# A change to a kernel

A Trainium2 kernel in raw Bass. Each change is traced through the code before it is run; then its result is given, and at the end why.

## The inputs

From the reference program:

~~~python
D_MODEL = 1024
BATCH = 1
SEQ = 512
DEPTH = 2
N_MIXERS = 2
N_RWKV = (DEPTH + 1) // 2
N_CONV = DEPTH // 2
RWKV_HEAD = 64
RWKV_HEADS = D_MODEL // RWKV_HEAD
D_DECAY_LORA = 64
D_AAA_LORA = 64
D_GATE_LORA = 128
N_LERP = 6
LNX_EPS = RWKV_HEAD * 1e-5
CONV_WIDTH = 31
CONV_LN_EPS = 1e-5
N_GROUPS = 4
EXPERTS_PER_GROUP = 8
N_EXPERTS = N_GROUPS * EXPERTS_PER_GROUP
TOP_K = 2
D_EXPERT = D_MODEL // 4
RMS_EPS = 1e-6
kernel_name = "hybrid_rwkv7_conformer_hmoe"
_drawn_inputs = setup_inputs
def setup_inputs(seed: int = 0) -> dict:
    key = jax.random.key(seed)
    ks = iter(jax.random.split(key, 64))
    D, f = D_MODEL, jnp.float32
    def nrm(shape, scale):
        return jax.random.normal(next(ks), shape, f) * scale
    def unif(shape, lo, hi):
        return jax.random.uniform(next(ks), shape, f, lo, hi)
    n_idx = jnp.arange(D, dtype=f) / (D - 1)
    w0_base = -7.0 + 5.0 * n_idx ** 0.9 + 0.5
    inp = {}
    inp["x"] = nrm((BATCH, SEQ, D), 1.0)
    inp["norm1_g"] = 1.0 + nrm((DEPTH, D), 0.02)
    inp["norm2_g"] = 1.0 + nrm((DEPTH, D), 0.02)
    inp["final_g"] = 1.0 + nrm((D,), 0.02)
    R = N_RWKV
    inp["rwkv_mu"] = unif((R, N_LERP, D), 0.0, 1.0)
    inp["rwkv_w_rkv"] = nrm((R, 3, D, D), D ** -0.5)
    inp["rwkv_w0"] = w0_base[None] + nrm((R, D), 0.1)
    inp["rwkv_w1"] = nrm((R, D, D_DECAY_LORA), D ** -0.5)
    inp["rwkv_w2"] = nrm((R, D_DECAY_LORA, D), 0.1 * D_DECAY_LORA ** -0.5)
    inp["rwkv_a0"] = nrm((R, D), 0.1)
    inp["rwkv_a1"] = nrm((R, D, D_AAA_LORA), D ** -0.5)
    inp["rwkv_a2"] = nrm((R, D_AAA_LORA, D), 0.1 * D_AAA_LORA ** -0.5)
    inp["rwkv_g1"] = nrm((R, D, D_GATE_LORA), D ** -0.5)
    inp["rwkv_g2"] = nrm((R, D_GATE_LORA, D), D_GATE_LORA ** -0.5)
    inp["rwkv_k_k"] = 0.85 + nrm((R, D), 0.02)
    inp["rwkv_k_a"] = 1.0 + nrm((R, D), 0.02)
    inp["rwkv_r_k"] = -0.04 + nrm((R, RWKV_HEADS, RWKV_HEAD), 0.02)
    inp["rwkv_ln_g"] = 1.0 + nrm((R, D), 0.02)
    inp["rwkv_ln_b"] = nrm((R, D), 0.02)
    inp["rwkv_w_o"] = nrm((R, D, D), D ** -0.5)
    Cn = N_CONV
    inp["conv_w_pw1"] = nrm((Cn, D, 2 * D), D ** -0.5)
    inp["conv_b_pw1"] = nrm((Cn, 2 * D), 0.02)
    inp["conv_w_dw"] = nrm((Cn, CONV_WIDTH, D), CONV_WIDTH ** -0.5)
    inp["conv_b_dw"] = nrm((Cn, D), 0.02)
    inp["conv_ln_g"] = 1.0 + nrm((Cn, D), 0.02)
    inp["conv_ln_b"] = nrm((Cn, D), 0.02)
    inp["conv_w_pw2"] = nrm((Cn, D, D), D ** -0.5)
    inp["conv_b_pw2"] = nrm((Cn, D), 0.02)
    inp["moe_w_group"] = nrm((DEPTH, D, N_GROUPS), D ** -0.5)
    inp["moe_b_group"] = nrm((DEPTH, N_GROUPS), 0.01)
    inp["moe_w_expert"] = nrm((DEPTH, D, N_EXPERTS), D ** -0.5)
    inp["moe_b_expert"] = nrm((DEPTH, N_EXPERTS), 0.01)
    inp["moe_w_gate"] = nrm((DEPTH, N_EXPERTS, D, D_EXPERT), D ** -0.5)
    inp["moe_w_up"] = nrm((DEPTH, N_EXPERTS, D, D_EXPERT), D ** -0.5)
    inp["moe_w_down"] = nrm((DEPTH, N_EXPERTS, D_EXPERT, D), D_EXPERT ** -0.5)
    return inp
def setup_inputs(seed=0):
    import zlib
    import numpy as np
    out = dict(_drawn_inputs(seed))
    spreads = {}
    factors = {'final_g': 3.004,
     'rwkv_w1': 3.97,
     'rwkv_w2': 3.971,
     'conv_b_pw1': 2.74,
     'conv_ln_b': 2.846,
     'conv_b_pw2': 3.231,
     'moe_b_expert': 2.922}
    for name, (base, spread) in spreads.items():
        noise = np.random.default_rng([zlib.crc32(name.encode()), seed]).standard_normal(out[name].shape)
        drawn = base * np.exp(spread * noise) if base else spread * noise
        out[name] = __import__('jax').numpy.asarray(drawn.astype(out[name].dtype))
    for name, factor in factors.items():
        out[name] = (out[name] * factor).astype(out[name].dtype)
    return out
~~~

## The kernel

This version passes the check below. Parts that the changes do not touch are left out, as marked.

~~~python
import numpy as np
import concourse.bass as bass
from concourse import mybir
from contextlib import ExitStack
D = 1024
T = 512
DEPTH = 2
P = 128
TT = T // P
C = D // P
N_EXP = 32
N_GRP = 4
# ... lines 13 to 20 stand in the diff
LN_EPS = 1e-5
class Arena:
    def __init__(self, tensor, start=0):
        self.tensor, self.at = tensor, start
    def take(self, *shape, parts=P):
        n = 1
        for s in shape:
            n *= s
        v = self.tensor[0:parts, self.at:self.at + n]
        self.at += n
        assert self.at <= self.tensor.shape[1], (self.at, self.tensor.shape)
        if len(shape) == 2:
            v = v.rearrange("p (a b) -> p a b", b=shape[1])
        if len(shape) == 3:
            v = v.rearrange("p (a b c) -> p a b c", b=shape[1], c=shape[2])
        return v
class Steps:
    def __init__(self, sem, n=0):
        self.sem, self.n = sem, n
# ... lines 40 to 45 left out
        self.made, self.sem, self.at, self.per_trip = made, sem, at, per_trip
    def by(self, trip):
        return self.per_trip * trip + self.at
# ... lines 49 to 55 left out
class Turn:
    def __init__(self, sem, before):
        self.sem, self.before = sem, before
    def by(self, n):
        return self.before + n
def bass_hybrid_rwkv7_conformer_hmoe(nc, a, out):
    fp32 = mybir.dt.float32
    bf16 = mybir.dt.bfloat16
    u32 = mybir.dt.uint32
    i32 = mybir.dt.int32
# ... lines 66 to 69 left out
    with ctx:
        def sb(name, shape, dt=fp32):
            return ctx.enter_context(nc.sbuf_tensor(name, shape, dt))
        def sem(name):
            return ctx.enter_context(nc.semaphore(name))
        h = sb("h", [P, TT, D])
        ident = sb("ident", [P, P])
# ... lines 77 to 86 left out
        big = sb("big", [P, 43980])
        TAPS = a["conv_w_dw"].shape[1]
        conv_w1 = sb("conv_w1", [P, 2 * C * 2 * P])
# ... lines 90 to 92 left out
        bank = [psum[:, i * 512:(i + 1) * 512] for i in range(8)]
# ... lines 94 to 96 left out
        rows = [nc.dram_tensor(f"rows{i}", [T, D], fp32, kind="Internal").ap() for i in range(DEPTH)]
        wg_rows = a["moe_w_gate"].rearrange("l e (p c) f -> (l e) p c f", p=P)
# ... lines 99 to 106 stand in the diff
        NORM_GROUPS = (ALL_TILES, EACH_TILE, LAST_ALONE, EACH_TILE, LAST_ALONE)
# ... lines 108 to 112 left out
        def norm_turns(stage):
            return (Turn(norm_squares, TT * stage),
# ... lines 115 to 120 stand in the diff
                self.layer = layer
                self.n_params = 5
                self.g_row = m.take(D)
# ... lines 124 to 130 stand in the diff
                self.dead_at_end = m.at
                over = Arena(big, hnT_at)
                self.xT = [over.take(C, P) for _ in range(2)]
# ... lines 134 to 140 stand in the diff
                self.gmax = m.take(TT, 8)
# ... lines 142 to 165 left out
                self.far = m.take(N_EXP)
# ... lines 167 to 196 stand in the diff
                self.gate_up_done = sem("gate_up_done" + s)
                self.silu_ready = sem("silu_ready" + s)
                self.z_ready = sem("z_ready" + s)
                self.zT_in_psum = sem("zT_in_psum" + s)
                self.zT_ready = sem("zT_ready" + s)
                self.down_done = sem("down_done" + s)
# ... lines 203 to 209 stand in the diff
        const_step = sem("const_step")
        h_in = [sem(f"h_in{t}") for t in range(TT)]
        pool_tick = sem("pool_tick")
        pe_tick = sem("pe_tick")
# ... lines 214 to 244 left out
        FREE2 = 2
        FREE1 = 1
        def sp_moe_params(m, sp):
            i = m.layer
            with nc.allow_non_contiguous_dma("small router tables"):
                sp.dma_start(m.g_row, a["norm2_g"][i:i + 1, :].broadcast_to([P, D])).then_inc(m.params_in, 16)
                sp.dma_start(m.w_route[:, :, 0:N_GRP],
                             a["moe_w_group"][i].rearrange("(p c) g -> p c g", p=P)).then_inc(m.params_in, 16)
                sp.dma_start(m.w_route[:, :, N_GRP:],
                             a["moe_w_expert"][i].rearrange("(p c) g -> p c g", p=P)).then_inc(m.params_in, 16)
                sp.dma_start(m.b_route[:, 0:N_GRP],
# ... lines 256 to 283 stand in the diff
            if g == 0:
# ... lines 285 to 290 left out
            rstd = m.rstd[:, first:end]
            act.wait_ge(m.rstd_step.sem, m.rstd_step.by(3 * g + 1))
            nc.scalar.activation(rstd, rstd, ACT.Ln).then_inc(m.rstd_step.sem, 1)
            act.wait_ge(m.rstd_step.sem, m.rstd_step.by(3 * g + 2))
            nc.scalar.activation(rstd, rstd, ACT.Exp, scale=-0.5).then_inc(m.rstd_step.sem, 1)
        def act_norm(m, act, tile_ready, groups):
            def columns(g):
                for t in range(*groups[g]):
                    act.wait_ge(m.hnT_in_psum.sem, m.hnT_in_psum.by(t + 1))
                    for half in range(2):
                        nc.scalar.copy(m.hnT[:, 4 * half:4 * half + 4, t * P:(t + 1) * P],
                                       bank[NORM_BANKS[t % 2][half]].rearrange("p (c t) -> p c t", t=P)
                                       ).then_inc(m.hnT_ready.sem, 1)
# ... lines 304 to 329 left out
        def pe_norm_columns(m, pe, t):
# ... lines 331 to 333 left out
            rows = m.hn[t % len(m.hn)].rearrange("p (f c) -> p c f", c=C)
# ... lines 335 to 344 left out
        N_LOGITS = N_GRP + N_EXP
        def pe_logits(m, mixer, pe, t):
            pe.wait_ge(m.hnT_ready.sem, m.hnT_ready.by(2 * t + 2))
            if t == 0:
# ... lines 349 to 366 stand in the diff
            pe_logits(m, mixer, pe, 1)
# ... lines 368 to 373 left out
        def act_moe_norm(m, mixer, act):
            def square(t):
                act.wait_ge(mixer.mixed, t + 1)
# ... lines 377 to 379 left out
            def root(t):
                rstd = m.rstd[:, t:t + 1]
                act.wait_ge(m.rstd_step.sem, m.rstd_step.by(3 * t + 1))
                nc.scalar.activation(rstd, rstd, ACT.Ln).then_inc(m.rstd_step.sem, 1)
                act.wait_ge(m.rstd_step.sem, m.rstd_step.by(3 * t + 2))
                nc.scalar.activation(rstd, rstd, ACT.Exp, scale=-0.5).then_inc(m.rstd_step.sem, 1)
            def columns(t):
                act.wait_ge(m.hnT_in_psum.sem, m.hnT_in_psum.by(t + 1))
                for half in range(2):
                    nc.scalar.copy(m.hnT[:, 4 * half:4 * half + 4, t * P:(t + 1) * P],
# ... lines 390 to 398 stand in the diff
                root(t)
            columns(0)
# ... lines 401 to 411 left out
        def dve_moe_norm(m, mixer, dve):
            for t in range(TT):
# ... lines 414 to 416 left out
                nc.vector.tensor_tensor(m.hn[t], h[:, t, :], m.g_row, ALU.mult).then_inc(m.hn_ready.sem, 1)
# ... lines 418 to 420 left out
        def dve_route(m, dve):
# ... lines 422 to 426 left out
            step(nc.vector.memset(m.gl, -3.0e38))
# ... lines 428 to 434 stand in the diff
            step(nc.vector.tensor_copy(m.gl[:, :, 0:N_GRP], m.logits[:, :, 0:N_GRP]))
# ... lines 436 to 467 left out
            for n in range(2):
                last = nc.vector.tensor_tensor(rhs[:, :, :, 2 + n, :], m.pick, token_high[:, n, :].unsqueeze(2).unsqueeze(3)
# ... lines 470 to 476 stand in the diff
            step(last)
# ... lines 478 to 482 left out
            step(nc.vector.tensor_scalar(m.over, round_starts[:], m.cmax, None, ALU.is_lt))
# ... lines 484 to 490 stand in the diff
            step(nc.vector.reciprocal(m.ediff, m.ediff))
            step(nc.vector.tensor_tensor(m.gate[:, 0, :], m.ediff, m.p_top, ALU.mult))
            step(nc.vector.tensor_tensor(m.gate[:, 1, :], m.gate[:, 0, :], m.eexp, ALU.mult))
# ... lines 494 to 501 stand in the diff
            total = bank[3][:, TT * N_EXP:(TT + 1) * N_EXP]
# ... lines 503 to 505 left out
            for t in range(TT - 1):
# ... lines 507 to 513 stand in the diff
        def dve_slots(m, dve):
            for i in range(TT * 2):
                nc.vector.tensor_scalar(m.hot[:, i, :], slot_of_col[:], m.rank[:, i // 2, i % 2:i % 2 + 1], None,
                                        ALU.is_equal).then_inc(m.hot_ready, 1)
        TABLE_STEPS, GATHER_TABLE, SCATTER_TABLE = 5, 4, 5
        def dve_tables(m, dve, r):
            S = TABLE_STEPS
            dve.wait_ge(m.hot_ready, TT * 2 * (r + 1))
            nc.vector.tensor_scalar(m.rank, m.rank, -float(SLOTS), None, ALU.add).then_inc(m.slot_step, 1)
            dve.wait_ge(m.slot_step, S * r + 1)
# ... lines 524 to 526 left out
            nc.vector.tensor_scalar(m.far, number, 0.0, FAR, ALU.is_equal, ALU.mult).then_inc(m.slot_step, 1)
# ... lines 528 to 535 left out
            nc.vector.tensor_tensor(m.scatter_at.bitcast(i32), m.idx, m.far, ALU.add).then_inc(m.slot_step, 1)
            dve.wait_ge(m.slot_step, S * r + SCATTER_TABLE)
        def pe_slots(m, pe, r):
            for i in range(TT * 2):
                pe.wait_ge(m.hot_ready, TT * 2 * r + i + 1)
                for n in range(2):
                    last = nc.tensor.matmul(bank[2][:, 0:2 * N_EXP], m.hot[:, i, :],
                                            m.route_rhs[:, i, 2 * n:2 * n + 2].rearrange("p n e -> p (n e)"),
                                            start=(i == 0 and n == 0), stop=(i == TT * 2 - 1 and n == 1))
            last.then_inc(m.slots_in_psum, 1)
        def pool_moe(m, pool):
            pool.sem_inc(m.z_ready, FREE2)
            pool.sem_inc(m.gate_up_done, FREE2)
            pool.sem_inc(m.down_done, FREE2)
# ... lines 550 to 618 stand in the diff
            pe.wait_ge(m.route, CODED)
# ... lines 620 to 727 stand in the diff
                nc.vector.scalar_tensor_tensor(out=h[:, t, :], in0=m.back[t][:, k * D:(k + 1) * D],
# ... lines 729 to 731 left out
        CH = 64
        HD = 64
        NCH = T // CH
        CP = NCH // 2
        PAIRS = D // P
# ... lines 737 to 739 left out
        class Rwkv:
            def __init__(self):
                m = Arena(big)
# ... lines 743 to 749 stand in the diff
                self.w_lora = m.take(2, P)
# ... lines 751 to 756 left out
                hn_at = m.at
# ... lines 758 to 835 left out
        rw = Rwkv()
# ... lines 837 to 914 left out
        LERPED = {n: (at, step) for n, at, step in ((1, 1, 2), (4, 2, 2), (5, 2 * C + 1, 1), (2, 3 * C + 1, 1),
# ... lines 916 to 1073 left out
            def flip(src, b, done):
                for i in range(CP):
                    last = nc.tensor.transpose(bank[b][:, i * P:(i + 1) * P], src[:, i * P:(i + 1) * P], ident[:])
                last.then_inc(done.now(), 1)
# ... lines 1078 to 1234 left out
            def take(s, dst, src, done):
                act.wait_ge(s.sem, s.by(q))
                nc.scalar.copy(dst, src).then_inc(done.now(), 1)
# ... lines 1238 to 1365 left out
        def pe_mix_out(m, pe, src, wts, src_ready, after, begun=0):
# ... lines 1367 to 1427 left out
        def dve_rwkv(m, dve):
# ... lines 1429 to 1456 left out
            dve_rwkv_pair(m, dve, PAIRS - 1, False, True)
        PAD = TAPS - 1
# ... lines 1459 to 1465 stand in the diff
            def __init__(self):
                m = Arena(big, top_of_ring(CONV_RING))
# ... lines 1468 to 1470 left out
                first = Arena(conv_w1)
# ... lines 1472 to 1482 left out
                self.sig = [m.take(T) for _ in range(2)]
                self.odd = [m.take(T) for _ in range(2)]
# ... lines 1485 to 1492 stand in the diff
                 self.gated, self.tap, self.co_ready, self.mean_ps, self.centred, self.sq_ready, self.var_ps,
                 self.rs_step, self.normed_, self.act_ready, self.mix_ps, self.mixed, self.bias_in, self.biased,
# ... lines 1495 to 1499 left out
        cv = Conv()
        def sp_conv_w1(m, sp, q, b):
            w1 = a["conv_w_pw1"][0].rearrange("(p c) (u q n) -> p c u q n", p=P, u=2, n=P)
            for u in range(2):
                src = w1[:, :, u, q, :] if isinstance(q, int) else \
                    w1[:, :, u, bass.ds(q, 1), :].rearrange("p c o n -> p c (o n)")
                sp.dma_start(m.w1[b][:, :, u, :], src).then_inc(m.w1_in0 if b == 0 else m.w1_in1, 16)
# ... lines 1507 to 1602 left out
        def dve_conv(m, dve, tile_ready):
# ... lines 1604 to 1648 left out
            for q in range(C):
                nc.vector.tensor_tensor(m.co[:, q, :], m.co[:, q, :], m.rs, ALU.mult).then_inc(m.normed_, 1)
# ... lines 1651 to 1662 left out
# ... lines 1663 to 1684 stand in the diff
            out_tiles = out.rearrange("b (t p) d -> (b t) p d", p=P)
            for t in range(TT):
                sp.wait_ge(fin.hn_ready.sem, fin.hn_ready.by(t + 1))
                sp.dma_start(out_tiles[t], fin.hn[t]).then_inc(fin.stored, 16)
            sp.wait_ge(fin.stored, 16 * TT)
        @block.gpsimd
        def _(pool):
# ... lines 1692 to 1695 left out
            pool_conv(cv, pool, lambda: pool.wait_ge(moe[0].h_step, 2 * TT))
            pool_moe(moe[1], pool)
        @block.scalar
        def _(act):
            act_rwkv(rw, act)
            for m, mixer in ((moe[0], rw), (moe[1], cv)):
                act_moe_norm(m, mixer, act)
                act_route(m, act)
                rounds = act_moe(m, act)
# ... lines 1705 to 1747 left out
~~~

## The check

Each version is built for the chip and then run in the instruction-level simulator with its race detector on. The run must end, and the outputs must be finite and agree with the reference within bounds. A version can fail by a data race, a semaphore race, a deadlock, NaN or inf, wrong values, a read of memory that it has not written, or a refusal by the build. The simulator fills memory that was never written with NaN and refuses most reads of bytes that still belong to an earlier tile. The race detector takes semaphore waits and drains, with what follows from them, as order. Queue order serves between TensorE's matmuls and transposes, except in the row-tile case below; on another engine it does not order a compute instruction's write after an earlier compute instruction's read, whatever the distance. It also counts as data races, when nothing orders them, two engines on one PSUM bank and 32-partition quadrant, reads included; two matmuls from different row tiles of one tiling mode into one bank and quadrant; and two Pool instructions in which different Q7 cores both read or both write the same 16 partitions, the cores being counted from each operand's start partition. A wait on an engine's compute instruction covers its earlier compute instructions. Most reads of SBUF or PSUM bytes last written under another tensor's name are refused, padding included.

## Change 1, to the kernel above

~~~diff
--- before.py
+++ after.py
@@ -13,8 +13,10 @@
 PER_GRP = N_EXP // N_GRP
 F_EXP = 256
 SLOTS = 64
-RING = 4
-NG = N_EXP // RING
+SLOTS_WHOLE = 4
+RING = 6
+N_PAIRS = N_EXP // 2
+Y_RING = 4
 RMS_EPS = 1e-6
 FAR = 60000.0
 LNX_EPS = 64e-5
@@ -99,8 +101,14 @@
         wu_rows = a["moe_w_up"].rearrange("l e (p c) f -> (l e) p c f", p=P)
         wd_rows = a["moe_w_down"].rearrange("l e (k p) d -> (l e) p k d", p=P)
         top = Arena(big)
-        ring = [dict(up=top.take(2, C, F_EXP), down=top.take(2, D)) for _ in range(RING)]
+        ring_up, ring_down = [], []
+        for _ in range(SLOTS_WHOLE):
+            ring_up.append(top.take(2, C, F_EXP))
+            ring_down.append(top.take(2, D))
         stage_base = top.at
+        last_region = big.shape[1] - C * T
+        ring_up.append(Arena(big, last_region).take(2, C, F_EXP))
+        ring_up.append(Arena(conv_w1).take(2, C, F_EXP))
         EACH_TILE = tuple((t, t + 1) for t in range(TT))
         LAST_ALONE = ((0, TT - 1), (TT - 1, TT))
         ALL_TILES = ((0, TT),)
@@ -115,6 +123,14 @@
                     Turn(norm_rstd_step, 3 * sum(len(g) for g in NORM_GROUPS[:stage])),
                     Turn(norm_hn_ready, TT * stage), Turn(norm_hnT_in_psum, TT * stage),
                     Turn(norm_hnT_ready, 2 * TT * stage))
+        moe_rows_stored = sem("moe_rows_stored")
+        moe_logitsT_in_psum = sem("moe_logitsT_in_psum")
+        moe_logitsT_ready = sem("moe_logitsT_ready")
+        moe_logits_in_psum = sem("moe_logits_in_psum")
+        moe_scaled = sem("moe_scaled")
+        moe_exp_ready = sem("moe_exp_ready")
+        moe_rank_in_psum = sem("moe_rank_in_psum")
+        moe_back_in = [sem(f"moe_back_in{t}") for t in range(TT)]
         class Moe:
             def __init__(self, layer):
                 m = Arena(big, stage_base)
@@ -124,7 +140,11 @@
                 self.w_route = m.take(C, N_GRP + N_EXP)
                 self.b_route = m.take(N_GRP + N_EXP)
                 self.ss, self.rstd = m.take(TT), m.take(TT)
+                hn_at = m.at
                 self.hn = [m.take(D) for _ in range(TT)]
+                rest = Arena(big, hn_at)
+                self.up = ring_up
+                self.down = ring_down + [rest.take(2, D) for _ in range(RING - SLOTS_WHOLE)]
                 self.x = [m.take(D) for _ in range(2)]
                 hnT_at = m.at
                 self.hnT = m.take(C, T)
@@ -134,7 +154,7 @@
                 self.silu = [m.take(P) for _ in range(2)]
                 self.z = [m.take(P) for _ in range(2)]
                 self.zT = [m.take(2, SLOTS) for _ in range(2)]
-                self.y = [over.take(D // 2) for _ in range(RING)]
+                self.y = [over.take(D // 2) for _ in range(Y_RING)]
                 n = N_GRP + N_EXP
                 self.logits = m.take(TT, n)
                 self.gl = m.take(TT, 8)
@@ -167,30 +187,29 @@
                 self.idx = m.take(N_EXP)
                 self.logitsT = m.take(T)
                 self.scatter_at = m.take(N_EXP)
-                self.scatter_now = m.take(RING)
-                self.gather_at = m.take(N_EXP // 2)
-                self.gather_now = m.take(2)
+                self.gather_at = m.take(N_PAIRS)
+                assert m.at <= last_region, m.at
                 self.back = [big[:, stage_base // 2 + 2 * D * t:stage_base // 2 + 2 * D * (t + 1)] for t in range(TT)]
                 s = f"{layer}"
                 self.params_in = sem("moe_params_in" + s)
                 (self.squares, self.rstd_step, self.hn_ready, self.hnT_in_psum,
                  self.hnT_ready) = norm_turns(1 + 2 * layer)
-                self.rows_stored = sem("rows_stored" + s)
+                self.rows_stored = Turn(moe_rows_stored, 16 * TT * layer)
                 self.x_in = [sem(f"x_in{b}_" + s) for b in range(2)]
-                self.logitsT_in_psum = sem("logitsT_in_psum" + s)
-                self.logitsT_ready = sem("logitsT_ready" + s)
-                self.logits_in_psum = sem("logits_in_psum" + s)
-                self.scaled = sem("scaled" + s)
+                self.logitsT_in_psum = Turn(moe_logitsT_in_psum, TT * layer)
+                self.logitsT_ready = Turn(moe_logitsT_ready, TT * layer)
+                self.logits_in_psum = Turn(moe_logits_in_psum, TT * layer)
+                self.scaled = Turn(moe_scaled, TT * layer)
                 self.route = sem("route" + s)
-                self.exp_ready = sem("exp_ready" + s)
-                self.rank_in_psum = sem("rank_in_psum" + s)
+                self.exp_ready = Turn(moe_exp_ready, 2 * layer)
+                self.rank_in_psum = Turn(moe_rank_in_psum, 1 * layer)
                 self.rounds_ready = sem("rounds_ready" + s)
                 self.hot_ready = sem("hot_ready" + s)
                 self.slots_in_psum = sem("slots_in_psum" + s)
                 self.slot_step = sem("slot_step" + s)
                 self.round_done = sem("round_done" + s)
-                self.w_in = [sem(f"w_in{j}_" + s) for j in range(RING)]
-                self.index_ready = sem("index_ready" + s)
+                self.up_in = [sem(f"up_in{j}_" + s) for j in range(RING)]
+                self.down_in = [sem(f"down_in{j}_" + s) for j in range(RING)]
                 self.gather_step = sem("gather_step" + s)
                 self.xT_in_psum = sem("xT_in_psum" + s)
                 self.xT_ready = sem("xT_ready" + s)
@@ -203,7 +222,7 @@
                 self.y_ready = sem("y_ready" + s)
                 self.y_stored = [sem(f"y_stored{b}_" + s) for b in range(2)]
                 self.y_free = sem("y_free" + s)
-                self.back_in = [sem(f"back_in{t}_" + s) for t in range(TT)]
+                self.back_in = [Turn(moe_back_in[t], 16 * layer) for t in range(TT)]
                 self.h_step = sem("h_step" + s)
         moe = [Moe(i) for i in range(DEPTH)]
         consts_ready = sem("consts_ready")
@@ -256,28 +275,38 @@
                              a["moe_b_group"][i:i + 1, :].broadcast_to([P, N_GRP])).then_inc(m.params_in, 16)
                 sp.dma_start(m.b_route[:, N_GRP:],
                              a["moe_b_expert"][i:i + 1, :].broadcast_to([P, N_EXP])).then_inc(m.params_in, 16)
-        def sp_load_expert(m, sp, j, e):
-            n = m.layer * N_EXP + e
-            for src, dst in ((wg_rows, ring[j]["up"][:, 0]), (wu_rows, ring[j]["up"][:, 1]), (wd_rows, ring[j]["down"])):
-                s = src[n:n + 1] if isinstance(n, int) else src[bass.ds(n, 1)]
-                sp.dma_start(dst, s.rearrange("o p k f -> (o p) k f")).then_inc(m.w_in[j], 16)
-        def sp_moe_weights(m, sp, first, then=lambda: None):
-            for j, free in first:
-                free()
-                sp_load_expert(m, sp, j, j)
-            with sp.Fori(1, NG) as g:
-                for j in range(RING):
-                    sp.wait_ge(m.down_done, FREE2 + 4 * g + (j - 3))
-                    sp_load_expert(m, sp, j, g * RING + j)
-            then()
+        LOADS = [len(range(j, N_EXP, RING)) for j in range(RING)]
+        def sp_load_up(m, sp, e):
+            n, j = m.layer * N_EXP + e, e % RING
+            sp.dma_start(m.up[j][:, 0], wg_rows[n]).then_inc(m.up_in[j], 16)
+            sp.dma_start(m.up[j][:, 1], wu_rows[n]).then_inc(m.up_in[j], 16)
+        def sp_load_down(m, sp, e):
+            n, j = m.layer * N_EXP + e, e % RING
+            sp.dma_start(m.down[j], wd_rows[n]).then_inc(m.down_in[j], 16)
+        def sp_load_both(m, sp, e):
+            sp_load_up(m, sp, e)
+            sp_load_down(m, sp, e)
+        def sp_moe_weights(m, sp):
+            for e in range(RING, N_EXP + 1):
+                if e < N_EXP:
+                    sp.wait_ge(m.gate_up_done, FREE2 + e - RING + 1)
+                    sp_load_up(m, sp, e)
+                if e > RING:
+                    sp.wait_ge(m.down_done, FREE2 + e - 1 - RING + 1)
+                    sp_load_down(m, sp, e - 1)
             sp.wait_ge(m.rounds_ready, 1)
             rounds = sp.value_load(m.rounds[0:1, 0:1].bitcast(i32), min_val=1, max_val=T // SLOTS)
             with sp.If(rounds > 1):
                 with sp.Fori(1, rounds) as r:
-                    with sp.Fori(0, NG) as g:
-                        for j in range(RING):
-                            sp.wait_ge(m.down_done, FREE2 + N_EXP * r + 4 * g + (j - 3))
-                            sp_load_expert(m, sp, j, g * RING + j)
+                    def user_before(e):
+                        return e - RING if e >= RING else e + RING * (LOADS[e] - 1) - N_EXP
+                    for e in range(N_EXP + 1):
+                        if e < N_EXP:
+                            sp.wait_ge(m.gate_up_done, N_EXP * r + (FREE2 + user_before(e) + 1))
+                            sp_load_up(m, sp, e)
+                        if e:
+                            sp.wait_ge(m.down_done, N_EXP * r + (FREE2 + user_before(e - 1) + 1))
+                            sp_load_down(m, sp, e - 1)
             return rounds
         def act_norm_rows(m, act, tile_ready, groups, g):
             first, end = groups[g]
@@ -349,18 +378,18 @@
                 pe.wait_ge(m.params_in, 16 * m.n_params)
                 pe.wait_ge(mixer.mixed, TT - 1)
             if t >= 2:
-                pe.wait_ge(m.logitsT_ready, t - 1)
+                pe.wait_ge(m.logitsT_ready.sem, m.logitsT_ready.by(t - 1))
             for c in range(C):
                 last = nc.tensor.matmul(bank[LOGIT_BANKS[t]][0:N_LOGITS, 0:P], m.w_route[:, c, :],
                                         m.hnT[:, c, t * P:(t + 1) * P], start=(c == 0), stop=(c == C - 1))
-            last.then_inc(m.logitsT_in_psum, 1)
+            last.then_inc(m.logitsT_in_psum.sem, 1)
         def pe_flip_logits(m, mixer, pe, t):
             if t == 0:
                 pe.wait_ge(mixer.mixed, TT)
-            pe.wait_ge(m.logitsT_ready, t + 1)
+            pe.wait_ge(m.logitsT_ready.sem, m.logitsT_ready.by(t + 1))
             nc.tensor.transpose(bank[FLIP_BANKS[t]][:, t * N_LOGITS:(t + 1) * N_LOGITS],
                                 m.logitsT[0:N_LOGITS, t * P:(t + 1) * P],
-                                ident[0:N_LOGITS, 0:N_LOGITS]).then_inc(m.logits_in_psum, 1)
+                                ident[0:N_LOGITS, 0:N_LOGITS]).then_inc(m.logits_in_psum.sem, 1)
         def pe_route_last(m, mixer, pe):
             pe_norm_columns(m, pe, TT - 2)
             pe_logits(m, mixer, pe, 0)
@@ -390,9 +419,9 @@
                                    bank[NORM_BANKS[t % 2][half]].rearrange("p (c t) -> p c t", t=P)
                                    ).then_inc(m.hnT_ready.sem, 1)
             def logits(t):
-                act.wait_ge(m.logitsT_in_psum, t + 1)
+                act.wait_ge(m.logitsT_in_psum.sem, m.logitsT_in_psum.by(t + 1))
                 nc.scalar.copy(m.logitsT[0:N_LOGITS, t * P:(t + 1) * P], bank[LOGIT_BANKS[t]][0:N_LOGITS, 0:P]
-                               ).then_inc(m.logitsT_ready, 1)
+                               ).then_inc(m.logitsT_ready.sem, 1)
             nc.scalar.preload_act_table_set("natural_log_exp_and_others")
             for t in range(2):
                 square(t)
@@ -428,7 +457,7 @@
             dve.wait_ge(m.rstd_step.sem, m.rstd_step.by(3 * TT))
             for t in range(TT):
                 if t in (0, TT - 1):
-                    dve.wait_ge(m.logits_in_psum, TT - 1 if t == 0 else TT)
+                    dve.wait_ge(m.logits_in_psum.sem, m.logits_in_psum.by(TT - 1 if t == 0 else TT))
                 last = nc.vector.scalar_tensor_tensor(out=m.logits[:, t, :], in0=bank[FLIP_BANKS[t]][:, t * n:(t + 1) * n],
                                                       scalar=m.rstd[:, t:t + 1], in1=m.b_route, op0=ALU.mult, op1=ALU.add)
             step(last)
@@ -470,7 +499,7 @@
                                                .broadcast_to([P, TT, 2, N_EXP]), ALU.mult)
             coded = st.done(last)
             assert coded == CODED
-            dve.wait_ge(m.rank_in_psum, 1)
+            dve.wait_ge(m.rank_in_psum.sem, m.rank_in_psum.by(1))
             ranks = bank[3][:, 0:TT * N_EXP].rearrange("p (t e) -> p t e", e=N_EXP)
             for k in range(2):
                 last = nc.vector.tensor_tensor(m.ranked[:, :, k, :], ranks, m.pick[:, :, k, :], ALU.mult)
@@ -484,7 +513,7 @@
             step(nc.vector.tensor_reduce(m.n_over, m.over, AX.X, ALU.add))
             nc.vector.tensor_scalar(m.rounds.bitcast(i32), m.n_over, 1.0, None, ALU.add).then_inc(m.rounds_ready, 1)
             dve_tables(m, dve, 0)
-            dve.wait_ge(m.exp_ready, 2)
+            dve.wait_ge(m.exp_ready.sem, m.exp_ready.by(2))
             step(nc.vector.tensor_reduce(m.gsum, m.gexp, AX.X, ALU.add))
             step(nc.vector.reciprocal(m.p_top, m.gsum))
             step(nc.vector.tensor_scalar(m.ediff, m.eexp, 1.0, None, ALU.add))
@@ -494,8 +523,8 @@
         PICKED, GATES_SHIFTED, CODED = 14, 16, 17
         def act_route(m, act):
             act.wait_ge(m.route, GATES_SHIFTED)
-            nc.scalar.activation(m.gexp, m.gexp, ACT.Exp).then_inc(m.exp_ready, 1)
-            nc.scalar.activation(m.eexp, m.ediff, ACT.Exp).then_inc(m.exp_ready, 1)
+            nc.scalar.activation(m.gexp, m.gexp, ACT.Exp).then_inc(m.exp_ready.sem, 1)
+            nc.scalar.activation(m.eexp, m.ediff, ACT.Exp).then_inc(m.exp_ready.sem, 1)
         def pe_ranks(m, pe):
             pe.wait_ge(m.route, PICKED)
             pe.wait_ge(consts_ready, 2)
@@ -507,7 +536,7 @@
                 last = nc.tensor.matmul(bank[3][:, (t + 1) * N_EXP:(TT + 1) * N_EXP].rearrange("p (u e) -> p u e", e=N_EXP),
                                         ones16[:], m.picks[:, t:t + 1, :].broadcast_to([P, TT - t, N_EXP]), start=False,
                                         stop=(t == TT - 2), skip_group_check=True)
-            last.then_inc(m.rank_in_psum, 1)
+            last.then_inc(m.rank_in_psum.sem, 1)
         def load_rounds(m, eng):
             eng.wait_ge(m.rounds_ready, 1)
             return eng.value_load(m.rounds[0:1, 0:1].bitcast(i32), min_val=1, max_val=T // SLOTS)
@@ -550,69 +579,52 @@
             pool.sem_inc(m.y_ready, FREE2)
             pool.sem_inc(m.zT_ready, FREE1)
             pool.sem_inc(m.xT_ready, FREE1)
-            pool.sem_inc(m.y_free, RING)
+            pool.sem_inc(m.y_free, Y_RING)
             pool.sem_inc(m.round_done, 1)
             for t in range(TT):
                 pool.wait_ge(m.rstd_step.sem, m.rstd_step.by(3 * t + 3))
                 pool.wait_ge(m.hnT_in_psum.sem, m.hnT_in_psum.by(t + 1))
-                nc.gpsimd.tensor_scalar(m.hn[t], m.hn[t], m.rstd[:, t:t + 1], None, ALU.mult).then_inc(m.scaled, 1)
-                pool.wait_ge(m.scaled, t + 1)
-                pool.dma_start(rows[m.layer][t * P:(t + 1) * P, :], m.hn[t]).then_inc(m.rows_stored, 16)
+                nc.gpsimd.tensor_scalar(m.hn[t], m.hn[t], m.rstd[:, t:t + 1], None, ALU.mult).then_inc(m.scaled.sem, 1)
+                pool.wait_ge(m.scaled.sem, m.scaled.by(t + 1))
+                pool.dma_start(rows[m.layer][t * P:(t + 1) * P, :], m.hn[t]).then_inc(m.rows_stored.sem, 16)
             pool.wait_ge(m.squares.sem, m.squares.by(TT))
             for b in range(2):
                 nc.gpsimd.memset(m.x[b], 0.0).then_inc(m.gather_step, 1)
             pool.wait_ge(m.gather_step, 2)
-            pool.wait_ge(m.rows_stored, 16 * TT)
+            pool.wait_ge(m.rows_stored.sem, m.rows_stored.by(16 * TT))
             rounds = load_rounds(m, pool)
             with pool.Fori(0, rounds) as r:
                 pool.wait_ge(m.slot_step, TABLE_STEPS * r + GATHER_TABLE)
                 pool.sem_inc(pool_tick)
-                def gather(p, b, first=False):
-                    n = NG * 2 * r + p
-                    if not first:
-                        pool.wait_ge(m.xT_in_psum, n - 1)
+                def gather(p):
+                    if p >= 2:
+                        pool.wait_ge(m.xT_in_psum, N_PAIRS * r + p - 1)
                         pool.sem_inc(pool_tick)
-                    nc.gpsimd.tensor_copy(m.gather_now[:, b:b + 1].bitcast(i32),
-                                          m.gather_at[:, bass.ds(p, 1)].bitcast(i32)).then_inc(m.gather_step, 1)
-                    pool.wait_ge(m.gather_step, n + 3)
-                    pool.sem_inc(pool_tick)
                     nc.gpsimd.indirect_dma_start(
-                        m.x[b], None, rows[m.layer],
-                        bass.IndirectOffsetOnAxis(ap=m.gather_now[:, b:b + 1].bitcast(u32), axis=0),
-                        bounds_check=T - 1, oob_is_err=False).then_inc(m.x_in[b], 16)
-                def scatter(g, j):
-                    n, e = N_EXP * r + 4 * g + j, 4 * g + j
-                    pool.wait_ge(m.y_ready, FREE2 + n + 1)
-                    pool.sem_inc(pool_tick)
-                    nc.gpsimd.tensor_copy(m.scatter_now[:, j:j + 1].bitcast(i32),
-                                          m.scatter_at[:, bass.ds(e, 1)].bitcast(i32)).then_inc(m.index_ready, 1)
-                    pool.wait_ge(m.index_ready, n + 1)
+                        m.x[p % 2], None, rows[m.layer],
+                        bass.IndirectOffsetOnAxis(ap=m.gather_at[:, p:p + 1].bitcast(u32), axis=0),
+                        bounds_check=T - 1, oob_is_err=False).then_inc(m.x_in[p % 2], 16)
+                def scatter(e):
+                    pool.wait_ge(m.y_ready, N_EXP * r + (FREE2 + e + 1))
                     pool.sem_inc(pool_tick)
                     nc.gpsimd.indirect_dma_start(
                         chosen[m.layer],
-                        bass.IndirectOffsetOnAxis(ap=m.scatter_now[:, j:j + 1].bitcast(u32), axis=0),
-                        m.y[j], None, bounds_check=T * 4 - 1, oob_is_err=False).then_inc(m.y_stored[j % 2], 16)
-                def scattered(g, j):
-                    pool.wait_ge(m.y_stored[j % 2], 16 * (NG * 2 * r + 2 * g + j // 2) + 16)
+                        bass.IndirectOffsetOnAxis(ap=m.scatter_at[:, e:e + 1].bitcast(u32), axis=0),
+                        m.y[e % Y_RING], None, bounds_check=T * 4 - 1, oob_is_err=False).then_inc(m.y_stored[e % 2], 16)
+                def scattered(e):
+                    pool.wait_ge(m.y_stored[e % 2], 16 * (N_EXP // 2) * r + 16 * (e // 2 + 1))
                     pool.sem_inc(m.y_free)
                 for p in range(4):
-                    gather(p, p % 2, first=p < 2)
+                    gather(p)
                 pool.wait_ge(m.slot_step, TABLE_STEPS * r + SCATTER_TABLE)
                 pool.sem_inc(pool_tick)
-                scatter(0, 0)
-                with pool.Fori(0, NG - 2) as g:
-                    for j in range(RING):
-                        scatter(g + (j + 1) // RING, (j + 1) % RING)
-                        if j % 2 == 0:
-                            gather(2 * g + (4 + j // 2), j // 2)
-                        scattered(g, j)
-                for j in range(RING):
-                    scatter(NG - 2 + (j + 1) // RING, (j + 1) % RING)
-                    scattered(NG - 2, j)
-                for j in range(RING):
-                    if j + 1 < RING:
-                        scatter(NG - 1, j + 1)
-                    scattered(NG - 1, j)
+                scatter(0)
+                for e in range(N_EXP):
+                    if e + 1 < N_EXP:
+                        scatter(e + 1)
+                    if e % 2 == 0 and e // 2 + 4 < N_PAIRS:
+                        gather(e // 2 + 4)
+                    scattered(e)
                 pool.sem_inc(m.round_done, 1)
             return rounds
         def pe_moe(m, pe):
@@ -620,108 +632,111 @@
             pe_slots(m, pe, 0)
             rounds = load_rounds(m, pe)
             with pe.Fori(0, rounds) as r:
-                def columns(p, i, b):
-                    pe.wait_ge(m.x_in[b], 16 * NG * r + 16 * i + 16)
-                    pe.wait_ge(m.xT_ready, FREE1 + NG * 2 * r + p)
-                    wide = m.x[b].rearrange("p (f c) -> p c f", c=C)
+                def columns(p):
+                    pe.wait_ge(m.x_in[p % 2], 16 * (N_PAIRS // 2) * r + 16 * (p // 2 + 1))
+                    pe.wait_ge(m.xT_ready, N_PAIRS * r + (FREE1 + p))
+                    wide = m.x[p % 2].rearrange("p (f c) -> p c f", c=C)
                     for c in range(C):
                         last = nc.tensor.transpose(bank[c // 4][:, (c % 4) * P:(c % 4 + 1) * P], wide[:, c, :], ident[:])
                     last.then_inc(m.xT_in_psum, 1)
-                def gate_up(g, j):
-                    n = N_EXP * r + 4 * g + j
-                    if j % 2 == 0:
-                        pe.wait_ge(m.xT_ready, FREE1 + 1 + NG * 2 * r + 2 * g + j // 2)
-                    pe.wait_ge(m.w_in[j], 48 * NG * r + 48 * g + 48)
-                    pe.wait_ge(m.z_ready, n + 1)
-                    o = bank[4 + j % 2]
+                def flip(e):
+                    pe.wait_ge(m.z_ready, N_EXP * r + (FREE2 + e + 1))
+                    pe.wait_ge(m.zT_ready, N_EXP * r + (FREE1 + e))
+                    nc.tensor.transpose(bank[3][:, 0:P], m.z[e % 2], ident[:]).then_inc(m.zT_in_psum, 1)
+                def gate_up(e):
+                    j = e % RING
+                    if e % 2 == 0:
+                        pe.wait_ge(m.xT_ready, N_PAIRS * r + (FREE1 + e // 2 + 1))
+                    pe.wait_ge(m.up_in[j], 32 * LOADS[j] * r + 32 * (e // RING + 1))
+                    pe.wait_ge(m.z_ready, N_EXP * r + (e + 1))
+                    o = bank[4 + e % 2]
                     for c in range(C):
+                        if c == C // 2 and e:
+                            flip(e - 1)
                         for half in range(2):
                             last = nc.tensor.matmul(
                                 o[half * SLOTS:(half + 1) * SLOTS, 0:F_EXP].rearrange("p (u f) -> p u f", u=2),
-                                m.xT[j // 2][:, c, (j % 2) * SLOTS:(j % 2 + 1) * SLOTS],
-                                ring[j]["up"][:, :, c, half * P:(half + 1) * P], start=(c == 0), stop=(c == C - 1))
+                                m.xT[e // 2 % 2][:, c, (e % 2) * SLOTS:(e % 2 + 1) * SLOTS],
+                                m.up[j][:, :, c, half * P:(half + 1) * P], start=(c == 0), stop=(c == C - 1))
                     last.then_inc(m.gate_up_done, 1)
-                def down(g, j):
-                    n = N_EXP * r + 4 * g + j
-                    pe.wait_ge(m.z_ready, FREE2 + 1 + n)
-                    pe.wait_ge(m.zT_ready, FREE1 + n)
-                    nc.tensor.transpose(bank[3][:, 0:P], m.z[j % 2], ident[:]).then_inc(m.zT_in_psum, 1)
-                    pe.wait_ge(m.zT_ready, FREE1 + 1 + n)
-                    pe.wait_ge(m.y_ready, n + 1)
+                def down(e):
+                    j = e % RING
+                    pe.wait_ge(m.zT_ready, N_EXP * r + (FREE1 + e + 1))
+                    pe.wait_ge(m.y_ready, N_EXP * r + (e + 1))
+                    pe.wait_ge(m.down_in[j], 16 * LOADS[j] * r + 16 * (e // RING + 1))
                     for k in range(2):
                         for half in range(2):
-                            last = nc.tensor.matmul(bank[6 + j % 2][half * SLOTS:(half + 1) * SLOTS, :],
-                                                    m.zT[j % 2][:, k, :],
-                                                    ring[j]["down"][:, k, half * 512:(half + 1) * 512],
+                            last = nc.tensor.matmul(bank[6 + e % 2][half * SLOTS:(half + 1) * SLOTS, :],
+                                                    m.zT[e % 2][:, k, :],
+                                                    m.down[j][:, k, half * 512:(half + 1) * 512],
                                                     start=(k == 0), stop=(k == 1))
                     last.then_inc(m.down_done, 1)
-                columns(0, 0, 0)
-                gate_up(0, 0)
-                with pe.Fori(0, NG - 1) as g:
-                    for j in range(RING):
-                        if j % 2 == 0:
-                            columns(2 * g + (j // 2 + 1), g + j // 2, 1 - j // 2)
-                        gate_up(g + (j + 1) // RING, (j + 1) % RING)
-                        down(g, j)
-                pe.wait_ge(m.slot_step, TABLE_STEPS * r + GATHER_TABLE)
-                pe.sem_inc(pe_tick)
-                pe_slots(m, pe, r + 1)
-                columns(2 * NG - 1, NG - 1, 1)
-                for j in range(RING):
-                    if j + 1 < RING:
-                        gate_up(NG - 1, j + 1)
-                    down(NG - 1, j)
+                columns(0)
+                gate_up(0)
+                for e in range(N_EXP):
+                    if e == N_EXP - 4:
+                        pe.wait_ge(m.slot_step, TABLE_STEPS * r + GATHER_TABLE)
+                        pe.sem_inc(pe_tick)
+                        pe_slots(m, pe, r + 1)
+                    if e % 2 == 0 and e + 2 < N_EXP:
+                        columns(e // 2 + 1)
+                    if e + 1 < N_EXP:
+                        gate_up(e + 1)
+                    else:
+                        flip(e)
+                    down(e)
         def act_moe(m, act):
             rounds = load_rounds(m, act)
             with act.Fori(0, rounds) as r:
-                with act.Fori(0, NG) as g:
-                    for j in range(RING):
-                        n = N_EXP * r + 4 * g + j
-                        act.wait_ge(m.gate_up_done, FREE2 + 1 + n)
-                        act.wait_ge(m.z_ready, n + 1)
-                        nc.scalar.activation(m.silu[j % 2], bank[4 + j % 2][:, 0:P], ACT.Silu).then_inc(m.silu_ready, 1)
-                        act.wait_ge(m.zT_in_psum, n + 1)
-                        act.wait_ge(m.down_done, n + 1)
-                        nc.scalar.copy(m.zT[j % 2].rearrange("p k s -> p (k s)"), bank[3][:, 0:P]).then_inc(m.zT_ready, 1)
-                        act.wait_ge(m.down_done, FREE2 + 1 + n)
-                        act.wait_ge(m.y_free, n + 1)
-                        nc.scalar.copy(m.y[j], bank[6 + j % 2][:]).then_inc(m.y_ready, 1)
+                def silu(e):
+                    act.wait_ge(m.gate_up_done, N_EXP * r + (FREE2 + e + 1))
+                    act.wait_ge(m.z_ready, N_EXP * r + (e + 1))
+                    nc.scalar.activation(m.silu[e % 2], bank[4 + e % 2][:, 0:P], ACT.Silu).then_inc(m.silu_ready, 1)
+                def flipped(e):
+                    act.wait_ge(m.zT_in_psum, N_EXP * r + (e + 1))
+                    act.wait_ge(m.down_done, N_EXP * r + (e + 1))
+                    nc.scalar.copy(m.zT[e % 2].rearrange("p k s -> p (k s)"), bank[3][:, 0:P]).then_inc(m.zT_ready, 1)
+                def take_y(e):
+                    act.wait_ge(m.down_done, N_EXP * r + (FREE2 + e + 1))
+                    act.wait_ge(m.y_free, N_EXP * r + (e + 1))
+                    nc.scalar.copy(m.y[e % Y_RING], bank[6 + e % 2][:]).then_inc(m.y_ready, 1)
+                for e in range(N_EXP):
+                    silu(e)
+                    if e:
+                        take_y(e - 1)
+                    flipped(e)
+                take_y(N_EXP - 1)
             return rounds
         def dve_moe(m, dve):
             rounds = load_rounds(m, dve)
             with dve.Fori(0, rounds) as r:
-                def take_rows(p, b):
-                    dve.wait_ge(m.xT_in_psum, NG * 2 * r + p + 1)
-                    flat = m.xT[b].rearrange("p c s -> p (c s)")
+                def take_rows(p):
+                    dve.wait_ge(m.xT_in_psum, N_PAIRS * r + (p + 1))
+                    flat = m.xT[p % 2].rearrange("p c s -> p (c s)")
                     nc.vector.tensor_copy(flat[:, 0:512], bank[0][:])
                     nc.vector.tensor_copy(flat[:, 512:1024], bank[1][:]).then_inc(m.xT_ready, 1)
-                def gated(g, j):
-                    n = N_EXP * r + 4 * g + j
-                    dve.wait_ge(m.silu_ready, n + 1)
-                    nc.vector.tensor_tensor(m.z[j % 2], m.silu[j % 2], bank[4 + j % 2][:, P:2 * P],
+                def gated(e):
+                    dve.wait_ge(m.silu_ready, N_EXP * r + (e + 1))
+                    nc.vector.tensor_tensor(m.z[e % 2], m.silu[e % 2], bank[4 + e % 2][:, P:2 * P],
                                             ALU.mult).then_inc(m.z_ready, 1)
                 dve.wait_ge(m.down_done, FREE2 + N_EXP * r)
-                take_rows(0, 0)
-                with dve.Fori(0, NG - 1) as g:
-                    for j in range(RING):
-                        gated(g, j)
-                        if j % 2 == 0:
-                            take_rows(2 * g + (j // 2 + 1), 1 - j // 2)
-                dve_slots(m, dve)
-                for j in range(RING):
-                    gated(NG - 1, j)
-                    if j == 0:
-                        take_rows(2 * NG - 1, 1)
+                take_rows(0)
+                for e in range(N_EXP):
+                    if e == N_EXP - 4:
+                        dve_slots(m, dve)
+                    gated(e)
+                    if e % 2 == 0 and e + 2 < N_EXP:
+                        take_rows(e // 2 + 1)
                 dve_tables(m, dve, r + 1)
             return rounds
         def act_load_back(m, act, rounds):
             back = chosen[m.layer].rearrange("(t p c) n -> t p (c n)", p=P, c=4)
             act.wait_ge(m.round_done, rounds + 1)
             for t in range(TT):
-                act.dma_start(m.back[t], back[t]).then_inc(m.back_in[t], 16)
+                act.dma_start(m.back[t], back[t]).then_inc(m.back_in[t].sem, 16)
             return lambda t: act.wait_ge(m.h_step, 2 * (t + 1))
         def dve_combine(m, dve, t):
-            dve.wait_ge(m.back_in[t], 16)
+            dve.wait_ge(m.back_in[t].sem, m.back_in[t].by(16))
             for k in range(2):
                 if k:
                     dve.wait_ge(m.h_step, 2 * t + 1)
@@ -743,7 +758,7 @@
                 self.layer = 0
                 self.hnT = m.take(C, T)
                 self.xr, self.xk, self.xv = (m.take(C, T) for _ in range(3))
-                yg_at = big.shape[1] - PAIRS * T
+                yg_at = last_region
                 self.yg = big[:, yg_at:].rearrange("p (q t) -> p q t", t=T)
                 assert yg_at >= moe[0].dead_at_end
                 self.w = m.take(3, C, P)
@@ -1459,7 +1474,7 @@
         PE_TAPS = 5
         DVE_TAPS = TAPS - PE_TAPS
         B1A, B1B, BDW, CLG, CLB = range(5)
-        CONV_RING = RING // 2
+        CONV_RING = SLOTS_WHOLE // 2
         def top_of_ring(places):
             return places * (2 * C * F_EXP + 2 * D)
         class Conv:
@@ -1485,8 +1500,8 @@
                 self.diag = [m.take(PE_TAPS, P) for _ in range(2)]
                 self.mean = m.take(T)
                 self.rs = m.take(T)
-                m.at = max(m.at, moe[1].dead_at_end)
-                self.co = m.take(C, T)
+                assert m.at <= last_region
+                self.co = Arena(big, last_region).take(C, T)
                 self.sq = [self.u[b][:, 0:T] for b in range(2)]
                 (self.squares, self.rstd_step, self.hn_ready, self.hnT_in_psum, self.hnT_ready) = norm_turns(2)
                 (self.params_in, self.vec_in, self.w1_in0, self.w1_in1, self.w2_in, self.pads_ready, self.up_ps, self.sig_ready,
@@ -1663,22 +1678,37 @@
         @block.sync
         def _(sp):
             sp_rwkv(rw, sp)
-            def pairs_done():
-                sp.wait_ge(rw.pair_done, PAIRS)
-                sp_moe_params(moe[0], sp)
-            def conv_first():
-                for b in range(2):
-                    sp_conv_w1(cv, sp, b, b)
-            rounds = sp_moe_weights(moe[0], sp, ((2, lambda: None), (3, pairs_done),
-                                                 (0, lambda: sp.wait_ge(rw.mixed, TT)), (1, lambda: None)),
-                                    then=conv_first)
+            sp_load_both(moe[0], sp, 2)
+            sp_load_up(moe[0], sp, 5)
+            sp.wait_ge(rw.pair_done, PAIRS)
+            sp_moe_params(moe[0], sp)
+            sp_load_both(moe[0], sp, 3)
+            sp.wait_ge(rw.mixed, TT)
+            sp_load_both(moe[0], sp, 0)
+            sp_load_both(moe[0], sp, 1)
+            sp_load_up(moe[0], sp, 4)
+            sp.wait_ge(moe[0].rows_stored.sem, moe[0].rows_stored.by(16 * TT))
+            sp_load_down(moe[0], sp, 4)
+            sp_load_down(moe[0], sp, 5)
+            rounds = sp_moe_weights(moe[0], sp)
+            sp.wait_ge(moe[0].gate_up_done, FREE2 - 2 + N_EXP * rounds)
+            for b in range(2):
+                sp_conv_w1(cv, sp, b, b)
             sp_conv(cv, sp, lambda: sp.wait_ge(moe[0].down_done, FREE2 + N_EXP * rounds))
-            def conv_done():
-                sp.wait_ge(cv.act_ready, C)
-                sp_moe_params(moe[1], sp)
-                sp.wait_ge(cv.mixed, TT)
-            rounds = sp_moe_weights(moe[1], sp, ((0, lambda: None), (1, lambda: None), (2, conv_done),
-                                                 (3, lambda: None)))
+            sp_load_both(moe[1], sp, 0)
+            sp_load_both(moe[1], sp, 1)
+            sp.wait_ge(cv.up_ps, C)
+            sp_load_up(moe[1], sp, 5)
+            sp.wait_ge(cv.act_ready, C)
+            sp_moe_params(moe[1], sp)
+            sp.wait_ge(cv.mixed, TT)
+            sp_load_both(moe[1], sp, 2)
+            sp_load_both(moe[1], sp, 3)
+            sp_load_up(moe[1], sp, 4)
+            sp.wait_ge(moe[1].rows_stored.sem, moe[1].rows_stored.by(16 * TT))
+            sp_load_down(moe[1], sp, 4)
+            sp_load_down(moe[1], sp, 5)
+            rounds = sp_moe_weights(moe[1], sp)
             sp.wait_ge(moe[1].down_done, FREE2 + N_EXP * rounds)
             sp.dma_start(fin.g_row, a["final_g"].rearrange("(o d) -> o d", o=1).broadcast_to([P, D])
                          ).then_inc(fin.params_in, 16)
~~~

### Trace

1. The hunks, in order.
 - Constants: `RING` 4→6, with `SLOTS_WHOLE = 4`, `N_PAIRS = 16`, `Y_RING = 4`.
 - Ring: four whole slots, plus `ring_up[4]` at `last_region` and `ring_up[5]` in `conv_w1`.
 - Seven per-layer semaphores and `back_in` become shared `Turn`s.
 - `Moe`: `down[4..5]` overlay `hn`. `scatter_now` and `gather_now` go. `w_in` splits into `up_in` and `down_in`.
 - SP: separate up and down loads, unrolled by 32.
 - Norm, logits and route: waits go through `.by`.
 - Pool: offsets read straight from `gather_at` and `scatter_at`.
 - PE: `flip` moves inside `gate_up`. ACT: `take_y(e-1)` moves before `flipped(e)`. DVE: unrolled.
 - Rwkv and Conv: `yg` and `co` sit at `last_region`. The SP block is reordered.

2. Addresses, in floats. Up is 2·8·256 = 4096 and down is 2048, so four slots end at 24576 = `stage_base`. `last_region` = 43980−4096 = 39884, and `ring_up[4]` ends exactly at 43980. `conv_w1` holds 2·8·2·128 = 4096, so `ring_up[5]` fits exactly. `hn_at` starts four tiles of 1024, and `rest` takes 2·2048 = 4096: exactly `hn`, not `x`.

3. Do the new asserts hold? For Conv, the old `max(m.at, ...)` plus 4096 fitted in 43980, so `m.at <= 39884` follows. For Moe, `assert m.at <= last_region` depends on takes in left-out lines; the total cannot be formed.

4. Can the down 4 and 5 loads overwrite live `hn`? SP waits for `rows_stored.by(16 * TT)`, which is 64 for layer 0 and 128 for layer 1. Each store follows `scaled`, and the scaling follows `hnT_in_psum.by(t + 1)`, so the PE reads are over. The full DMA count means the stores have landed, as the Trainium skill's DMA page states. The overlay is safe.

5. Load counts. `LOADS` = [6,6,5,5,5,5], sum 32. An up load adds 32, and PE waits `32 * LOADS[j] * r + 32 * (e // RING + 1)`; a down load adds 16. First trip e=6: SP waits `gate_up_done` ≥ 2+1 = 3, expert 0 done. At e=7 up waits 4 (expert 1), and down 6 waits `down_done` ≥ 3 (expert 0). At e=20 up waits 17, expert 14, slot 2. At e=32 only down 31 remains, waiting 28, expert 25, slot 1. All match.

6. Later rounds. `user_before(0)` = 0+30−32 = −2, giving a wait of 32r+1. Expert 30 of the previous round makes 2+32(r−1)+31 = 32r+1. `user_before(5)` = −3 is expert 29, and `user_before(2)` = −6 is expert 26. Correct.

7. Could `gate_up_done` reach 3 without Pool's initial 2? PE's first `gate_up` needs `xT_ready` for pair 0, hence `x_in`, hence a gather that Pool issues after all its initial increments. The count is unambiguous.

8. The `conv_w1` handover. SP waits `FREE2 - 2 + N_EXP * rounds` = 32·rounds. The last slot 5 user is e=29, whose count is 2+32(rounds−1)+30 = 32·rounds. Exact. On the way back, `cv.up_ps` ≥ C guards the layer 1 load. Its increments are in left-out lines; one per q fits the value C. The first load into `conv_w1` precedes any printed user.

9. `last_region`. `yg` is finished at `rw.mixed` = TT before up 4 is loaded. `cv.co` is replaced after `cv.mixed` = TT. Conv's DVE follows `gated(31)`, which follows PE's gate-up of 28. No overlap. `back` covers 12288..20480, inside whole slots 2 and 3, after `round_done`. In `big`, layer 1's early loads use only 0..12288.

10. Direct offsets: may DVE rewrite `gather_at` while a gather reads it? `gather(15)` is issued at e=22. PE waits its full `x_in` count, and DVE's `take_rows(15)` waits for that PE transpose before `dve_tables(m, dve, r + 1)`. Closed. For `scatter_at`, DVE passes `gated(31)` before scatter 31 is sent. The deciding wait before its write would be in lines 524 to 526, left out. The old Pool copy also read `scatter_at` only after `y_ready`, so it needed protection up to nearly the same point. `round_done`, incremented after both last `y_stored` waits, is exactly what would cover the longer DMA read, but that wait is not visible.

11. Pool counts. `gather(p)` waits 16r+p−1, which is pair p−2 transposed. For p<2 of a later round, the earlier `scatter(31)` already implied pair 15. `scattered(e)` waits 256r+16(e//2+1). `scatter(e+2)` of the same parity is issued after `scattered(e)`, so no two in flight share a semaphore. `y_free` begins at 4 and reaches e+1 after `scattered(e-4)`, matching `take_y(e)`.

12. PE buffers. `gate_up(e)` waits `z_ready` ≥ 32r+e+1, so z(e−2) is done and bank 4+e%2 is free of both readers. `flip(e)` waits z(e) and `flipped(e-1)`, so bank 3 is free; it writes bank 3 between matmuls of bank 4 or 5, which clears no `has_written` bits of the open group. `gated(e)` overwrites `z[e%2]` only after `gate_up(e)`, itself behind `flip(e-2)` in `gate_up(e-1)`. `down(e)` waits `take_y(e-2)`, and `flipped(e)` waits `down(e-2)` for `zT`. `take_rows(p)` follows `gated(2p-2)`, so pair p−2 is consumed.

13. Is there a cycle? At a middle trip PE runs `gate_up(e+1)` with `flip(e)`, then `down(e)`, which needs `flipped(e)`. ACT runs `silu(e)`, `take_y(e-1)`, `flipped(e)`; `take_y(e-1)` needs `down(e-1)`, from PE's preceding trip, and scatter e−5. Pool's `scatter(e+1)` needs `take_y(e+1)`, behind `silu(e+2)`, whose rows are pair e/2+1, gathered long before. Pool's `gather(e/2+4)` then waits pair e/2+2, gathered at trip e−4. The last trip runs `flip(31)` alone, and ACT ends with `take_y(31)`. No cycle.

14. Slots at e=28. PE waits on `hot_ready` from `dve_slots`, which comes after DVE's `gated(27)` and before `gated(28)`. `gate_up(27)` ended in PE trip 26, and pair 14's columns are also in trip 26. DVE gets there unaided. Bank 2 is protected by `slot_step` ≥ 5r+4.

15. Shared `Turn`s. Offsets equal one layer's totals: 64, 4, 2, 1, 16. Layer 1's increments follow layer 0's consumers through `h_step` and the mixer. Semaphores: 16 per layer go (32 in all); 12 per layer and 11 shared come (35). Net +3; the full total is not visible.

16. Weighing. No printed line gives a fault. The riskiest new access is the weight DMA into `down[4]` over `hn`, closed by SP's wait on `rows_stored.by(16 * TT)`. What remains open is the Moe size assert, the unit of `cv.up_ps`, the hidden wait before `scatter_at` and the semaphore total. The forecast is that the version passes.

Verdict before the run: it passes the check (chance of passing: 83 in 100).

### Result

The version passed the check.

## Why change 1 passed

A near version failed with a data race:

~~~text
RaceCondition: Single-core race (core 0)
WRITE(conv_w1) without proper synchronization with prior op READ(conv_w1) which is PE instruction #5251, but this WRITE is only synchronized with PE instructions through #5245. The current op is SDMA packets on HWDGE queue of SP (qSPDynamicHW) engines 0,1,2,3,4,5,6,7,8,9,10,11,12,13,14,15 (#204 on engine 0).
Prior Instruction I-12691 :  PE Matmult out=[dt.float32@psum_set+1024:[[4096, 128], [1, 512]]] in=[dt.float32@big_set+27784:[[43980, 128], [1, 512]], dt.float32@conv_w1_set:[[4096, 128], [1, 128]]] start_tensor_calc=True stop_tensor_calc=False tile_size=(128, 128) tile_position=(0, 0) 
[cut]
~~~

From that version to this one:

~~~diff
--- before.py
+++ after.py
@@ -1698,4 +1698,5 @@
             sp_load_both(moe[1], sp, 0)
             sp_load_both(moe[1], sp, 1)
+            sp.wait_ge(cv.up_ps, C)
             sp_load_up(moe[1], sp, 5)
             sp.wait_ge(cv.act_ready, C)
~~~

The easiest place to break is `conv_w1`, which now serves twice: `ring_up.append(Arena(conv_w1).take(2, C, F_EXP))` lays MoE slot 5 over all 4096 floats of the buffer that the conformer's first projection fills through `sp_conv_w1`. Going into the convolution, SP waits `FREE2 - 2 + N_EXP * rounds` on `gate_up_done`, exactly the last slot 5 user, expert 29. Coming back, `sp.wait_ge(cv.up_ps, C)` stands before `sp_load_up(moe[1], sp, 5)`.

The near version differs only by lacking that wait. Its message names SP's HWDGE queue writing `conv_w1` while PE instruction #5251, a matmul with a `conv_w1` operand, is covered only through #5245. The writer is the slot 5 up load: the added wait acts only on what SP issues after it, and in the printed SP block that load is the first write of `conv_w1` from there on. The wait for all C column blocks extends the order over the last reads. The increments of `up_ps` are left out, but the passing run fits one per block.

The rule comes from the check: queue position on SP does not order a DMA write after a PE read; a semaphore wait must. The Trainium skill likewise says the engines are unsynchronised and meet only through semaphores.

On a chip. No chip run of this version is shown, and a pass in the simulator leaves that open.

The trace in hindsight. The forecast was right. Step 8 decided it: it took up both `conv_w1` handovers and closed the return with `cv.up_ps` ≥ C, the wait whose absence gives the near version's race. Its reading "one per q fits the value C" rests on left-out increments. Step 16 ranks the `hn` overlay as the riskiest access; that wait is sound, though no run shows it removed.



The pass settles, for the simulator, step 3's open Moe assert, step 10's unseen wait before `scatter_at` is rewritten (only so far as the run enters or ends a round), and step 15's semaphore total. Steps 3, 8, 10 and 15 leaned on left-out lines.

To carry over. When a change lends one phase's weight buffer to another phase's DMA ring, check both handovers: the DMA issuer must wait on a count that covers the last TensorE read of the previous use, not merely an earlier one.
